# A change to a kernel

A Trainium2 kernel in Tile. Each change is traced through the code before it is run; then its result is given, and at the end why.

## The inputs

From the reference program:

~~~python
D_MODEL = 4096
BATCH = 1
SEQ = 256
DEPTH = 1
HD_A = 64
H_A = D_MODEL // 128
H_KV = H_A // 8
GROUP = H_A // H_KV
WIDTH_A = H_A * HD_A
WINDOW = 128
BLK = WINDOW
H_B = D_MODEL // 256
DK = 128
DV = 128
WIDTH_B = H_B * DV
CONV_K = 4
CHUNK = 64
C_CONV = 2 * H_B * DK + H_B * DV
EPS = 1e-6
SPLIT_SIZES = (WIDTH_A, H_KV * HD_A, H_KV * HD_A, WIDTH_A, C_CONV, WIDTH_B, H_B, H_B, D_MODEL, D_MODEL)
N_IN = 2 * WIDTH_A + 2 * H_KV * HD_A + C_CONV + WIDTH_B + 2 * H_B + 2 * D_MODEL
kernel_name = 'hybrid_swa_sink_alibi_gated_deltanet_gated_merge'
_drawn_inputs = setup_inputs
def setup_inputs(seed: int = 0) -> dict:
    key = jax.random.key(seed)
    ks = jax.random.split(key, 13)
    f32 = jnp.float32
    x = jax.random.normal(ks[0], (BATCH, SEQ, D_MODEL), f32)
    pre_norm_g = 1.0 + 0.02 * jax.random.normal(ks[1], (DEPTH, D_MODEL), f32)
    w_in = jax.random.normal(ks[2], (DEPTH, D_MODEL, N_IN), f32) * (D_MODEL ** -0.5)
    sinks = jax.random.normal(ks[3], (DEPTH, H_A), f32)
    conv_w = jax.random.normal(ks[4], (DEPTH, CONV_K, C_CONV), f32) * (CONV_K ** -0.5)
    a_log = jnp.log(jax.random.uniform(ks[5], (DEPTH, H_B), f32, 1.0, 16.0))
    dt = jnp.exp(jax.random.uniform(ks[6], (DEPTH, H_B), f32, math.log(1e-3), math.log(1e-1)))
    dt_bias = dt + jnp.log(-jnp.expm1(-dt))
    gdn_norm_g = 1.0 + 0.02 * jax.random.normal(ks[7], (DEPTH, DV), f32)
    w_pa = jax.random.normal(ks[8], (DEPTH, WIDTH_A, D_MODEL), f32) * (WIDTH_A ** -0.5)
    w_pb = jax.random.normal(ks[9], (DEPTH, WIDTH_B, D_MODEL), f32) * (WIDTH_B ** -0.5)
    w_o = jax.random.normal(ks[10], (DEPTH, D_MODEL, D_MODEL), f32) * (D_MODEL ** -0.5)
    post_norm_g = 1.0 + 0.02 * jax.random.normal(ks[11], (DEPTH, D_MODEL), f32)
    return {'x': x, 'pre_norm_g': pre_norm_g, 'w_in': w_in, 'sinks': sinks, 'conv_w': conv_w,
            'a_log': a_log, 'dt_bias': dt_bias, 'gdn_norm_g': gdn_norm_g, 'w_pa': w_pa,
            'w_pb': w_pb, 'w_o': w_o, 'post_norm_g': post_norm_g}
def setup_inputs(seed=0):
    import zlib
    import numpy as np
    out = dict(_drawn_inputs(seed))
    spreads = {}
    factors = {}
    for name, (base, spread) in spreads.items():
        noise = np.random.default_rng([zlib.crc32(name.encode()), seed]).standard_normal(out[name].shape)
        drawn = base * np.exp(spread * noise) if base else spread * noise
        out[name] = jnp.asarray(drawn.astype(out[name].dtype))
    for name, factor in factors.items():
        out[name] = (out[name] * factor).astype(out[name].dtype)
    return out
~~~

## The kernel

This version passes the check below.

~~~python
from contextlib import ExitStack
import concourse.bass as bass
import concourse.tile as tile
from concourse import mybir
from concourse.masks import make_identity
from concourse._compat import with_exitstack
F32 = mybir.dt.float32
F32R = mybir.dt.float32r
AF = mybir.ActivationFunctionType
ALU = mybir.AluOpType
AX = mybir.AxisListType
PSUM = bass.MemoryType.PSUM
P = 128
T = 256
D = 4096
KT = D // P
WIDTH = 2048
KTB = WIDTH // P
H_A = 32
HD = 64
H_B = 16
EPS = 1e-6
LO, HI = 6, 14
BUDGET = 1.5
FINAL = 40
WARM = 11
WARM2 = 5
PL = 4
PB = 6
Y1 = 2
Y2 = 2
Y3 = 9
NEG = -1e30
OFF_QA = 0
OFF_KVA = 2048
OFF_ZA = 2560
OFF_QB = 4608
OFF_KB = 6656
OFF_VB = 8704
OFF_ZB = 10752
OFF_BA = 12800
OFF_GA = 12832
OFF_GB = 16928
def last(ap, n):
    return ap.unsqueeze(2).broadcast_to([ap.shape[0], ap.shape[1], n])
def mid(ap, n):
    return ap.unsqueeze(1).broadcast_to([ap.shape[0], n, ap.shape[1]])
@with_exitstack
def tile_hybrid_mixer(
    ctx: ExitStack,
    tc: tile.TileContext,
    x: bass.AP,
    pre_g: bass.AP,
    w_in: bass.AP,
    sinks: bass.AP,
    conv_w: bass.AP,
    a_log: bass.AP,
    dt_bias: bass.AP,
    gdn_g: bass.AP,
    w_pa: bass.AP,
    w_pb: bass.AP,
    w_o: bass.AP,
    post_g: bass.AP,
    out: bass.AP,
):
    nc = tc.nc
    V, S, G, PE = nc.vector, nc.scalar, nc.gpsimd, nc.tensor
    cp = ctx.enter_context(tc.tile_pool(name="consts", bufs=1, side="left"))
    wp = ctx.enter_context(tc.tile_pool(name="weights", bufs=3, side="left"))
    ev = ctx.enter_context(tc.tile_pool(name="evac", bufs=4, side="left"))
    mp = ctx.enter_context(tc.tile_pool(name="psmain", bufs=5, space=PSUM))
    sp = ctx.enter_context(tc.tile_pool(name="psside", bufs=3, space=PSUM))
    dp = ctx.enter_context(tc.tile_pool(name="scratch", bufs=1, space=bass.MemoryType.DRAM))
    hpool = tc.tile_pool(name="hpool", bufs=1, side="right")
    hp = hpool.__enter__()
    hT = hp.tile([P, KT, 512], F32R, name="hT")
    gbpool = tc.tile_pool(name="gbpool", bufs=1, side="right")
    gbp = gbpool.__enter__()
    gb = gbp.tile([P, KTB, T], F32, name="gb")
    ident = cp.tile([P, P], F32, name="ident")
    make_identity(nc, ident)
    ones = cp.tile([P, P], F32, name="ones")
    G.memset(ones, 1.0)
    sgt = cp.tile([P, P], F32, name="sgt")
    G.affine_select(out=sgt, in_=ones, pattern=[[-1, P]], compare_op=ALU.is_gt, fill=0.0, base=0, channel_multiplier=1)
    triu = cp.tile([P, P], F32, name="triu")
    G.affine_select(out=triu, in_=ones, pattern=[[1, P]], compare_op=ALU.is_ge, fill=0.0, base=0, channel_multiplier=-1)
    xinit = cp.tile([P, 256], F32, name="xinit")
    G.memset(xinit, 0.0)
    for m in range(4):
        G.memset(xinit[32 * m:32 * m + 32, 8 * m:256:33], 1.0)
    dm = cp.tile([P, 3, P], F32, name="dm")
    G.iota(dm[:, 1], pattern=[[1, P]], base=0, channel_multiplier=-1, allow_small_or_imprecise_dtypes=True)
    G.affine_select(out=dm[:, 0], in_=dm[:, 1], pattern=[[-1, P]], compare_op=ALU.is_ge, fill=NEG, base=0, channel_multiplier=1)
    G.affine_select(out=dm[:, 2], in_=dm[:, 1], pattern=[[-1, P]], compare_op=ALU.is_ge, fill=NEG, base=0, channel_multiplier=1)
    G.iota(dm[:, 1], pattern=[[1, P]], base=-P, channel_multiplier=-1, allow_small_or_imprecise_dtypes=True)
    G.affine_select(out=dm[:, 1], in_=dm[:, 1], pattern=[[1, P]], compare_op=ALU.is_gt, fill=NEG, base=0, channel_multiplier=-1)
    R = cp.tile([P, T], F32, name="R")
    rstd = cp.tile([P, 2], F32, name="rstd")
    cw = cp.tile([P, 192], F32, name="cw")
    beta = cp.tile([P, 2, H_B], F32, name="beta")
    gl = cp.tile([P, 2, H_B], F32, name="gl")
    egc = cp.tile([P, H_B], F32, name="egc")
    negc = cp.tile([P, H_B], F32, name="negc")
    etail = cp.tile([P, H_B], F32, name="etail")
    gdg = cp.tile([P, 1], F32, name="gdg")
    sink = cp.tile([P, H_A], F32, name="sink")
    pgT = cp.tile([P, KT], F32, name="pgT")
    ghi = cp.tile([P, 2, H_B], F32R, name="ghi")
    glo = cp.tile([P, 2, H_B], F32R, name="glo")
    sgr = cp.tile([P, P], F32R, name="sgr")
    S.copy(sgr, sgt)
    mhalf = cp.tile([P, 8], F32, name="mhalf")
    G.memset(mhalf, -0.5)
    phalf = cp.tile([P, 8], F32, name="phalf")
    G.memset(phalf, 0.5)
    chains = []
    def spawn(chain):
        n = next(chain, None)
        if n is not None:
            chains.append([chain, n - 1])
    def advance(entry):
        if entry[1] > 0:
            entry[1] -= 1
            return True
        n = next(entry[0], None)
        if n is None:
            return False
        entry[1] = n - 1
        return True
    def tick():
        for entry in list(chains):
            if not advance(entry):
                chains.remove(entry)
    def drain():
        while chains:
            tick()
    def urgent(level):
        return tc.high_priority(offset=1000000 * level)
    newest = [None]
    heads = [None]
    unit = [0]
    def split(raw):
        hi = wp.tile([P, 2, 512], F32R, name="hi")
        lo = wp.tile([P, 2, 512], F32R, name="lo")
        with urgent(2):
            S.copy(hi, raw)
            newest[0] = V.tensor_tensor(lo, raw, hi.bitcast(F32), op=ALU.subtract).ins
        return hi, lo
    def split_first(raw, kt):
        hi = wp.tile([P, 2, 512], F32R, name="hi")
        lo = wp.tile([P, 2, 512], F32R, name="lo")
        with urgent(2):
            for i in range(2):
                x_part(0, kt + i)
                if kt + i == 1:
                    for _ in range(WARM2):
                        PE.transpose(warm[:, 0:P], ident, ident)
                with tc.issue_after(lead[0]):
                    lead[0] = S.copy(hi[:, i], raw[:, i]).ins
                with tc.issue_after(lead[1]):
                    lead[1] = V.tensor_tensor(lo[:, i], raw[:, i], hi[:, i].bitcast(F32), op=ALU.subtract).ins
        return hi, lo
    def load(w, k4, cols, pieces=1):
        raw = wp.tile([P, 4, 512], F32, name="raw")
        src = w[k4 * 512:(k4 + 1) * 512, cols].rearrange("(k p) n -> p k n", p=P)
        n = 4 // pieces
        for i in range(pieces):
            nc.sync.dma_start(raw[:, i * n:i * n + n], src[:, i * n:i * n + n])
            if pieces == 4 and i == 0:
                x_half(1)
        return raw
    def gemm(w, col0, mov, nkt, first=False):
        ps = [mp.tile([P, 512], F32, name="mm") for _ in range(4)]
        for k4 in range(nkt // 4):
            raw = load(w, k4, slice(col0, col0 + 512), (4, 2)[k4] if first and k4 < 2 else 1)
            if first:
                x_load(k4 + 1)
            if first and k4 == 0:
                parts = [split_first(raw[:, 2 * u:2 * u + 2], 2 * u) for u in range(2)]
            for u in range(2):
                if first and k4 == 0:
                    hi, lo = parts[u]
                elif first and k4 < PL:
                    i = 4 * k4 + 2 * u - 3
                    with tc.issue_after(x_ins[i][0]), tc.issue_after(x_ins[i][1]):
                        hi, lo = split(raw[:, 2 * u:2 * u + 2])
                else:
                    hi, lo = split(raw[:, 2 * u:2 * u + 2])
                order = [(nt, kk) for nt in range(4) for kk in range(2)]
                if first and k4 == 0:
                    order = [(nt, kk) for kk in range(2) for nt in range(4)]
                for nt, kk in order:
                    c = slice(nt * P, nt * P + P)
                    kt = 4 * k4 + 2 * u + kk
                    m = mov(kt)
                    if kt == nkt - 1:
                        PE.matmul(ps[nt][:, T:512], lo[:, kk, c], m[:, 0:T], start=False, stop=False, skip_group_check=True)
                        PE.matmul(ps[nt], hi[:, kk, c], m, start=False, stop=True, skip_group_check=True)
                    else:
                        PE.matmul(ps[nt], hi[:, kk, c], m, start=(kt == 0), stop=False, skip_group_check=True)
                        heads[0] = PE.matmul(ps[nt][:, T:512], lo[:, kk, c], m[:, 0:T], start=False, stop=False, skip_group_check=True).ins
                unit[0] = 2 * k4 + u
                tick()
        return ps
    def fold(dst, ps):
        with urgent(1):
            cr = ev.tile([P, T], F32, name="cr")
            S.copy(cr, ps[:, T:512])
            if dst is None:
                V.tensor_tensor(cr, ps[:, 0:T], cr, op=ALU.add)
            else:
                S.copy(dst, ps[:, 0:T])
                V.tensor_tensor(dst, dst, cr, op=ALU.add)
        return cr
    def scale_tokens(ap):
        V.tensor_tensor(ap, ap, mid(R, ap.shape[1]), op=ALU.mult)
    def movh(kt):
        return hT[:, kt]
    wpool = tc.tile_pool(name="delta", bufs=1, side="right")
    ws = wpool.__enter__()
    def side(shape=(4, P)):
        t = sp.tile([P, 512], F32, name="sd")
        return t.rearrange("p (a b) -> p a b", a=shape[0])
    gbf = gb.rearrange("p a b -> p (a b)")
    bar = gbf[:, 0:1024].rearrange("p (a b) -> p a b", a=KT)
    bt = gbf[0:64, 1024:1536]
    bah = []
    ssq = ws.tile([P, 2, 8], F32, name="ssq")
    al = ws.tile([P, H_B], F32, name="al")
    db = ws.tile([P, H_B], F32, name="db")
    xtags = ["kT", "c4", "c4", "qT", "vn", "w", "o", "B"]
    xt = {}
    def x_load(p):
        if p > 7:
            return
        xt[p] = ws.tile([P, 2, 512], F32, name=f"xt{p}", tag=xtags[p], bufs=2 if xtags[p] == "c4" else 1)
        src = x[:, p * 512:(p + 1) * 512].rearrange("(c p) n -> p c n", p=P)
        if p:
            nc.sync.dma_start(xt[p], src)
        else:
            x_half(0)
    def x_half(j):
        cs = slice(256 * j, 256 * j + 256)
        nc.sync.dma_start(xt[0][:, :, cs], x[:, cs].rearrange("(c p) n -> p c n", p=P))
    def x_part(p, j):
        kt = 4 * p + j
        pt = sp.tile([P, 512], F32, name="sd")
        with urgent(2), ExitStack() as es:
            for l in lead:
                es.enter_context(tc.issue_after(l))
            for c in range(2):
                PE.transpose(pt[:, c * P:(c + 1) * P], xt[p][:, c, j * P:(j + 1) * P], ident)
            ih = S.mul(hT[:, kt, 0:T], pt[:, 0:T], pgT[:, kt:kt + 1]).ins
            il = V.scalar_tensor_tensor(hT[:, kt, T:512], pt[:, 0:T], pgT[:, kt:kt + 1], hT[:, kt, 0:T].bitcast(F32), op0=ALU.mult, op1=ALU.subtract).ins
        if p:
            x_ins.append((ih, il))
        else:
            lead[:] = [ih, il]
    lead = []
    x_ins = []
    def x_squares(p):
        jk = ws.tile([P, 4, P], F32, name="jk")
        with tc.issue_after(x_ins[-1][0]):
            S.activation(jk, xt[p][:, 0].rearrange("p (a b) -> p a b", a=4), AF.Square, accum_out=ssq[:, 0, p:p + 1])
        jk2 = ws.tile([P, 4, P], F32, name="mt", bufs=2)
        xv = xt[p][:, 1].rearrange("p (a b) -> p a b", a=4)
        with tc.issue_after(x_ins[-1][1]):
            V.scalar_tensor_tensor(jk2, xv, 1.0, xv, op0=ALU.mult, op1=ALU.mult, accum_out=ssq[:, 1, p:p + 1])
    def row_scale():
        ms = ws.tile([P, 2], F32, name="ms")
        V.tensor_reduce(ms, ssq, axis=AX.X, op=ALU.add)
        V.tensor_scalar(ms, ms, 1.0 / D, EPS, op0=ALU.mult, op1=ALU.add)
        G.tensor_tensor(rstd, ms, mhalf[:, 0:2], op=ALU.pow)
        pt = sp.tile([P, 512], F32, name="sd")
        for c in range(2):
            rb = ws.tile([P, P], F32, name="rb", bufs=2)
            V.tensor_scalar(rb, ones, rstd[:, c:c + 1], None, op0=ALU.mult)
            PE.matmul(pt[:, c * P:(c + 1) * P], rb, ident, start=True, stop=True)
        V.tensor_copy(R, pt[:, 0:T])
    warm = sp.tile([P, 512], F32, name="sd")
    def start_chain():
        nc.sync.dma_start(pgT, pre_g)
        x_load(0)
        with urgent(3):
            for i in range(WARM):
                t = PE.transpose(warm[:, 0:P], ident, ident)
        lead[:] = [t.ins]
        yield 1
        for p in range(1, 8):
            lead[:] = [heads[0]] if p < PL else []
            x_part(p, 0)
            x_part(p, 1)
            yield 1
            lead[:] = [heads[0]] if p < PL else []
            x_part(p, 2)
            x_part(p, 3)
            if p == PB:
                nc.sync.dma_start(bar, w_in[:, OFF_BA:OFF_BA + 32].rearrange("(k p) n -> p k n", p=P))
                nc.sync.dma_start(cw, conv_w)
                nc.sync.dma_start(al, a_log[0, :].partition_broadcast(P))
                nc.sync.dma_start(db, dt_bias[0, :].partition_broadcast(P))
                nc.sync.dma_start(sink, sinks[0, :].partition_broadcast(P))
                nc.sync.dma_start(gdg, gdn_g)
            if p >= 3:
                x_squares(p - 3)
            if p < 7:
                yield 1
        for p in range(5, 8):
            x_squares(p)
        row_scale()
        yield Y1
        for i in range(2):
            b = ws.tile([P, 16, 64], F32R, name=f"bah{i}", tag=("dec", "blx")[i])
            with tc.issue_after(newest[0]):
                S.copy(b[:, :, 0:32], bar[:, 16 * i:16 * i + 16])
                V.tensor_tensor(b[:, :, 32:64], bar[:, 16 * i:16 * i + 16], b[:, :, 0:32].bitcast(F32), op=ALU.subtract)
            bah.append(b)
        yield Y2
        ps = sp.tile([P, 512], F32, name="sd")
        for kt in range(KT):
            PE.matmul(ps[0:64], bah[kt // 16][:, kt % 16], hT[:, kt], start=(kt == 0), stop=(kt == KT - 1))
        S.copy(bt, ps[0:64])
        yield 2
        pt = sp.tile([P, 512], F32, name="sd")
        for c in range(4):
            PE.transpose(pt[:, c * 64:(c + 1) * 64], bt[:, c * P:(c + 1) * P], ident[0:64, 0:64])
        ab4 = ws.tile([P, 4, 64], F32, name="pr")
        V.tensor_copy(ab4.rearrange("p a b -> p (a b)"), pt[:, 0:256])
        ab = ws.tile([P, 2, 32], F32, name="ab")
        V.tensor_tensor(ab, ab4[:, 2:4, 0:32], ab4[:, 0:2, 32:64], op=ALU.add)
        V.tensor_tensor(ab, ab, ab4[:, 2:4, 32:64], op=ALU.add)
        V.tensor_tensor(ab, ab, ab4[:, 0:2, 0:32], op=ALU.add)
        V.tensor_tensor(ab, ab, last(rstd, 32), op=ALU.mult)
        S.activation(beta, ab[:, :, 0:16], AF.Sigmoid)
        z = ws.tile([P, 2, H_B], F32, name="z")
        V.tensor_tensor(z, ab[:, :, 16:32], mid(db, 2), op=ALU.add)
        e = ws.tile([P, 2, H_B], F32, name="e")
        V.scalar_tensor_tensor(e, z, -1.0, z, op0=ALU.mult, op1=ALU.min)
        S.activation(e, e, AF.Exp)
        S.activation(al, al, AF.Exp)
        t = ws.tile([P, 2, H_B], F32, name="t")
        V.tensor_scalar(t, e, 2.0, None, op0=ALU.add)
        V.reciprocal(t, t)
        V.tensor_tensor(t, t, e, op=ALU.mult)
        t2 = ws.tile([P, 2, H_B], F32, name="t2")
        V.tensor_tensor(t2, t, t, op=ALU.mult)
        acc = ws.tile([P, 2, H_B], F32, name="acc")
        V.tensor_scalar(acc, t2, 2.0 / 17, 2.0 / 15, op0=ALU.mult, op1=ALU.add)
        for n in (13, 11, 9, 7, 5, 3, 1):
            V.tensor_tensor(acc, acc, t2, op=ALU.mult)
            V.tensor_scalar(acc, acc, 2.0 / n, None, op0=ALU.add)
        V.tensor_tensor(acc, acc, t, op=ALU.mult)
        V.scalar_tensor_tensor(acc, z, 0.0, acc, op0=ALU.max, op1=ALU.add)
        V.scalar_tensor_tensor(gl, acc, -1.0, mid(al, 2), op0=ALU.mult, op1=ALU.mult)
        V.tensor_copy(ghi, gl)
        V.tensor_tensor(glo, gl, ghi.bitcast(F32), op=ALU.subtract)
        yield 11
        pt = sp.tile([P, 512], F32, name="sd")
        PE.matmul(pt[:, 0:H_B], triu, gl[:, 1], start=True, stop=True)
        PE.matmul(pt[:, H_B:2 * H_B], sgt, gl[:, 0], start=True, stop=True)
        S.activation(egc, pt[:, 0:H_B], AF.Exp)
        S.activation(etail, pt[:, H_B:2 * H_B], AF.Exp)
        V.tensor_scalar(negc, egc, -1.0, None, op0=ALU.mult)
    cin = ws.tile([P, 4, 260], F32, name="cin")
    V.memset(cin[:, :, 0:4], 0.0)
    xd = ws.tile([P, 2, 4, P], F32, name="xd")
    G.memset(xd, 0.0)
    def conv_silu(ps, tbase, dst):
        for nt in range(4):
            fold(cin[:, nt, 4:260], ps[nt])
        scale_tokens(cin[:, :, 4:260])
        for nt in range(4):
            for j in range(4):
                w = cw[:, j * 48 + tbase + nt:j * 48 + tbase + nt + 1]
                src = cin[:, nt, 1 + j:1 + j + T]
                if j == 0:
                    S.mul(dst[:, nt], src, w)
                else:
                    V.scalar_tensor_tensor(dst[:, nt], src, w, dst[:, nt], op0=ALU.mult, op1=ALU.add)
        sg = ws.tile([P, 4, T], F32, name="sg")
        S.activation(sg, dst, AF.Sigmoid)
        V.tensor_tensor(dst, dst, sg, op=ALU.mult)
    def gate_silu(ps, dst, pool):
        for nt in range(4):
            fold(dst[:, nt], ps[nt])
        scale_tokens(dst)
        sg = pool.tile([P, 4, T], F32, name="sg")
        S.activation(sg, dst, AF.Sigmoid)
        V.tensor_tensor(dst, dst, sg, op=ALU.mult)
    def keys_chain(st, ps):
        h0 = st["h0"]
        kT = ws.tile([P, 4, T], F32, name="kT")
        st["kT"] = kT
        conv_silu(ps, 16 + h0, kT)
        yield 4
        dec = ws.tile([P, 2, 4, P], F32, name="dec")
        st["dec"] = dec
        for ch in range(2):
            gms = []
            for part in (ghi, glo):
                gm = ws.tile([P, 4, P], F32R, name="gm", tag="mt", bufs=2)
                V.tensor_tensor(gm, mid(triu, 4), last(part[:, ch, h0:h0 + 4].bitcast(F32), P), op=ALU.mult)
                gms.append(gm.rearrange("p a b -> p (a b)"))
            yield 2 if h0 or ch else Y3
            pt = sp.tile([P, 512], F32, name="sd")
            PE.matmul(pt, sgr, gms[0], start=True, stop=False)
            PE.matmul(pt, sgr, gms[1], start=False, stop=True)
            S.activation(dec[:, ch], pt.rearrange("p (a b) -> p a b", a=4), AF.Exp)
            G.affine_select(out=dec[:, ch], in_=dec[:, ch], pattern=[[0, 4], [1, P]], compare_op=ALU.is_ge, fill=0.0, base=0, channel_multiplier=-1)
        yield 1
        B = ws.tile([P, 2, 4, P], F32, name="B")
        k2 = ws.tile([P, 2, 4], F32, name="k2")
        brk = ws.tile([P, 2, 4], F32, name="brk")
        nk = ws.tile([P, 2, 4], F32, name="nk")
        st["brk"], st["nk"] = brk, nk
        for ch in range(2):
            cs = slice(ch * P, ch * P + P)
            pt = side()
            for h in range(4):
                PE.matmul(pt[:, h], kT[:, h, cs], kT[:, h, cs], start=True, stop=True)
            jk = ws.tile([P, 4, P], F32, name="jk")
            for h in range(4):
                V.scalar_tensor_tensor(jk[:, h], pt[:, h], 1.0, ident, op0=ALU.mult, op1=ALU.mult, accum_out=k2[:, ch, h:h + 1])
            V.tensor_scalar(k2[:, ch], k2[:, ch], EPS, None, op0=ALU.add)
            V.reciprocal(brk[:, ch], k2[:, ch])
            V.tensor_tensor(brk[:, ch], brk[:, ch], beta[:, ch, h0:h0 + 4], op=ALU.mult)
            for h in range(4):
                V.scalar_tensor_tensor(B[:, ch, h], pt[:, h], brk[:, ch, h:h + 1], dec[:, ch, h], op0=ALU.mult, op1=ALU.mult)
            yield 1
        G.tensor_tensor(nk.rearrange("p a b -> p (a b)"), k2.rearrange("p a b -> p (a b)"), phalf, op=ALU.pow)
        d1 = dp.tile([4, 8, 32, 32], F32, name="d1", bufs=2)
        Bv = B.rearrange("p a b c -> p (a b) c")
        for j in range(4):
            js = slice(32 * j, 32 * j + 32)
            nc.sync.dma_start(d1[j].rearrange("n a b -> a n b"), Bv[js, :, js])
        bl = ws.tile([P, 1024], F32, name="blx")
        for m in range(4):
            nc.sync.dma_start(bl[32 * m:32 * m + 32], d1.rearrange("j n a b -> (j n) (a b)"))
        yield 2
        V.memset(bl[:, 0:1024:33], -1.0)
        bl3 = bl.rearrange("p (a b) -> p b a", b=32)
        xs = ws.tile([P, 256], F32, name="xs")
        V.tensor_copy(xs, xinit)
        xs3 = xs.rearrange("p (a b) -> p a b", b=32)
        spent = 0.0
        for i in range(1, 32):
            pr = ws.tile([P, 8, 32], F32, name="pr")
            with tc.issue_after(newest[0]):
                V.tensor_tensor(pr[:, :, 0:i + 1], xs3[:, :, 0:i + 1], mid(bl3[:, i, 0:i + 1], 8), op=ALU.mult)
                V.tensor_reduce(xs3[:, :, i], pr[:, :, 0:i + 1], axis=AX.X, op=ALU.add, negate=True)
            spent += 0.38 + 0.017 * i
            if spent > BUDGET:
                spent = 0.0
                yield 1
                while i < FINAL and not LO <= unit[0] <= HI:
                    yield 1
        d2 = dp.tile([4, 8, 32, 32], F32, name="d2", bufs=2)
        d2f = d2.rearrange("j n a b -> (j n) (a b)")
        for m in range(4):
            nc.sync.dma_start(d2f[:, 256 * m:256 * m + 256], xs[32 * m:32 * m + 32])
        xdv = xd.rearrange("p a b c -> p (a b) c")
        for j in range(4):
            js = slice(32 * j, 32 * j + 32)
            nc.sync.dma_start(xdv[js, :, js], d2[j].rearrange("n a b -> a n b"))
        for j in range(4):
            G.memset(Bv[32 * j:32 * j + 32, :, 0:32 * j + 32], 0.0)
        yield 3
        X = ws.tile([P, 2, 4, P], F32, name="blx")
        st["X"] = X
        mt, cur, yd = [], [], []
        for ch in range(2):
            y = ws.tile([P, 4, P], F32, name="yd", tag="mt", bufs=2)
            V.transpose(y.rearrange("p a b -> p (a b)"), xd[:, ch].rearrange("p a b -> p (a b)"))
            yd.append(y)
        yield 5
        for ch in range(2):
            pt = side()
            for h in range(4):
                PE.matmul(pt[:, h], B[:, ch, h], yd[ch][:, h], start=True, stop=True)
            m = ws.tile([P, 4, P], F32, name="mt", bufs=2)
            S.copy(m, pt)
            mt.append(m)
            cur.append(xd[:, ch])
        yield 2
        vv = ws.tile([P, 2, 4, P], F32, name="vv", tag="o")
        for r in range(3):
            for ch in range(2):
                pt = side()
                for h in range(4):
                    PE.matmul(pt[:, h], mt[ch][:, h], cur[ch][:, h], start=True, stop=True)
                cur[ch] = vv[:, ch] if r < 2 else X[:, ch]
                V.tensor_tensor(cur[ch], xd[:, ch], pt, op=ALU.subtract)
            yield 2
        st["X ready"] = True
    def values_chain(st, ps):
        h0, kT, nk, brk = st["h0"], st["kT"], st["nk"], st["brk"]
        vT = ws.tile([P, 4, T], F32, name="c4", bufs=2)
        conv_silu(ps, 32 + h0, vT)
        yield 9
        vn = ws.tile([P, 2, 4, P], F32, name="vn")
        for ch in range(2):
            pt = side()
            for h in range(4):
                PE.transpose(pt[:, h], vT[:, h, ch * P:ch * P + P], ident)
            V.tensor_tensor(vn[:, ch], pt, last(nk[:, ch], P), op=ALU.mult)
        kk = ws.tile([P, 4, P], F32, name="kt", tag="jk")
        pt = side()
        for h in range(4):
            PE.transpose(pt[:, h], kT[:, h, 0:P], ident)
        V.tensor_tensor(kk, pt, last(etail[:, h0:h0 + 4], P), op=ALU.mult)
        yield 2
        while "X ready" not in st:
            yield 1
        X = st["X"]
        w = ws.tile([P, 2, 4, P], F32, name="w")
        pt = side()
        for h in range(4):
            PE.matmul(pt[:, h], X[:, 0, h], vn[:, 0, h], start=True, stop=True)
        V.tensor_tensor(w[:, 0], pt, last(brk[:, 0], P), op=ALU.mult)
        yield 2
        s1 = ws.tile([P, 4, P], F32, name="st")
        pt = side()
        for h in range(4):
            PE.matmul(pt[:, h], kk[:, h], w[:, 0, h], start=True, stop=True)
        S.copy(s1, pt)
        yield 2
        pt = side()
        for h in range(4):
            PE.matmul(pt[:, h], kT[:, h, P:T], s1[:, h], start=True, stop=True)
        for h in range(4):
            V.scalar_tensor_tensor(vn[:, 1, h], pt[:, h], negc[:, h0 + h:h0 + h + 1], vn[:, 1, h], op0=ALU.mult, op1=ALU.add)
        yield 2
        pt = side()
        for h in range(4):
            PE.matmul(pt[:, h], X[:, 1, h], vn[:, 1, h], start=True, stop=True)
        V.tensor_tensor(w[:, 1], pt, last(brk[:, 1], P), op=ALU.mult)
        st["w"], st["s1"] = w, s1
        yield 1
        st["w ready"] = True
    def queries_chain(st, ps):
        h0, kT, dec = st["h0"], st["kT"], st["dec"]
        qT = ws.tile([P, 4, T], F32, name="qT")
        conv_silu(ps, h0, qT)
        yield 7
        q2 = ws.tile([P, 2, 4], F32, name="q2")
        for ch in range(2):
            cs = slice(ch * P, ch * P + P)
            pt = side()
            for h in range(4):
                PE.transpose(pt[:, h], qT[:, h, cs], ident)
            jk = ws.tile([P, 4, P], F32, name="jk")
            for h in range(4):
                S.activation(jk[:, h], pt[:, h], AF.Square, accum_out=q2[:, ch, h:h + 1])
            pt = side()
            for h in range(4):
                PE.matmul(pt[:, h], kT[:, h, cs], qT[:, h, cs], start=True, stop=True)
            V.tensor_tensor(dec[:, ch], dec[:, ch], pt, op=ALU.mult)
            yield 1
        yield 1
        while "w ready" not in st:
            yield 1
        w, s1 = st["w"], st["s1"]
        o = ws.tile([P, 2, 4, P], F32, name="o")
        st["o"] = o
        o2 = ws.tile([P, 2, 4], F32, name="o2")
        f = ws.tile([P, 2, 4], F32, name="f")
        for ch in range(2):
            if ch == 1:
                pq = side()
                for h in range(4):
                    PE.matmul(pq[:, h], qT[:, h, P:T], s1[:, h], start=True, stop=True)
                V.tensor_tensor(o[:, 1], pq, last(egc[:, h0:h0 + 4], P), op=ALU.mult)
            pt = side()
            for h in range(4):
                PE.matmul(pt[:, h], dec[:, ch, h], w[:, ch, h], start=True, stop=True)
            if ch == 0:
                S.copy(o[:, 0], pt)
            else:
                V.tensor_tensor(o[:, 1], o[:, 1], pt, op=ALU.add)
            jk = ws.tile([P, 4, P], F32, name="jk")
            for h in range(4):
                S.activation(jk[:, h], o[:, ch, h], AF.Square, accum_out=o2[:, ch, h:h + 1])
            yield 1
        V.tensor_scalar(q2, q2, P * EPS, P * EPS * EPS, op0=ALU.mult, op1=ALU.add)
        V.scalar_tensor_tensor(o2, o2, 1.0 / P, q2, op0=ALU.mult, op1=ALU.add)
        G.tensor_tensor(f.rearrange("p a b -> p (a b)"), o2.rearrange("p a b -> p (a b)"), mhalf, op=ALU.pow)
        for ch in range(2):
            V.tensor_tensor(o[:, ch], o[:, ch], last(f[:, ch], P), op=ALU.mult)
        yield 3
        st["o ready"] = True
    def output_chain(st, ps):
        h0 = st["h0"]
        gz = ws.tile([P, 4, T], F32, name="c4", bufs=2)
        gate_silu(ps, gz, ws)
        yield 3
        while "o ready" not in st:
            yield 1
        o = st["o"]
        for hh in range(2):
            pt = side((2, T))
            for h in range(2):
                for ch in range(2):
                    PE.transpose(pt[:, h, ch * P:ch * P + P], o[:, ch, 2 * hh + h], ident)
            s = slice(2 * hh, 2 * hh + 2)
            V.scalar_tensor_tensor(gb[:, h0 + 2 * hh:h0 + 2 * hh + 2], pt, gdg, gz[:, s], op0=ALU.mult, op1=ALU.mult)
    spawn(start_chain())
    for gi in range(4):
        st = {"h0": 4 * gi}
        for chain, off in ((keys_chain, OFF_KB), (values_chain, OFF_VB), (queries_chain, OFF_QB), (output_chain, OFF_ZB)):
            ps = gemm(w_in, off + 512 * gi, movh, KT, first=(gi == 0 and off == OFF_KB))
            spawn(chain(st, ps))
    def split_gated(src, dst):
        for k in range(0, KTB, 4):
            S.copy(dst[:, k:k + 4, 0:T], src[:, k:k + 4])
            V.tensor_tensor(dst[:, k:k + 4, T:512], src[:, k:k + 4], dst[:, k:k + 4, 0:T].bitcast(F32), op=ALU.subtract)
    def gate(ps, dst):
        for nt in range(4):
            fold(dst[:, nt], ps[nt])
        scale_tokens(dst)
        S.activation(dst, dst, AF.Sigmoid)
    ps = gemm(w_in, OFF_GB, movh, KT)
    drain()
    wpool.__exit__(None, None, None)
    mpool = tc.tile_pool(name="mpool", bufs=1, side="left")
    mm_ = mpool.__enter__()
    m = [mm_.tile([P, 4, T], F32, name=f"m{c}") for c in range(8)]
    gate(ps, m[0])
    gspool = tc.tile_pool(name="gbsplit", bufs=1, side="right")
    gsp = gspool.__enter__()
    gbs = gsp.tile([P, KTB, 512], F32R, name="gbs")
    split_gated(gb, gbs)
    for c in range(1, 8):
        gate(gemm(w_in, OFF_GB + 512 * c, movh, KT), m[c])
    for c in range(8):
        ps = gemm(w_pb, 512 * c, lambda kt: gbs[:, kt], KTB)
        for nt in range(4):
            y = fold(None, ps[nt])
            with urgent(1):
                V.tensor_tensor(m[c][:, nt], m[c][:, nt], y, op=ALU.mult)
    gspool.__exit__(None, None, None)
    gbpool.__exit__(None, None, None)
    gapool = tc.tile_pool(name="gapool", bufs=1, side="right")
    gap = gapool.__enter__()
    ga = gap.tile([P, KTB, T], F32, name="ga")
    apool = tc.tile_pool(name="attn", bufs=1, side="right")
    ap = apool.__enter__()
    kv = ap.tile([P, 4, T], F32, name="kv")
    kx = ap.tile([P, 2, T], F32, name="kx")
    vt = ap.tile([P, 2, T], F32, name="vt")
    def kv_chain(ps):
        for nt in range(4):
            fold(kv[:, nt], ps[nt])
        scale_tokens(kv)
        nc.sync.dma_start(kx[0:64], kv[64:128, 0:2])
        nc.sync.dma_start(kx[64:128], kv[0:64, 0:2])
        yield 3
        pt = side((2, T))
        for c in range(2):
            for t in range(2):
                PE.transpose(pt[:, c, t * P:t * P + P], kv[:, 2 + t, c * P:c * P + P], ident)
        S.copy(vt, pt)
    def za_chain(st, ps):
        gz = ap.tile([P, 4, T], F32, name="gz")
        st["gz"] = gz
        gate_silu(ps, gz, ap)
        yield 1
    def qa_chain(st, ps):
        q = ap.tile([P, 4, T], F32, name="q")
        for nt in range(4):
            fold(q[:, nt], ps[nt])
        scale_tokens(q)
        yield 2
        st["q"] = q
        for nt in range(4):
            spawn(heads_chain(st, nt))
            yield 3
    def heads_chain(st, nt):
        g, q, gz = st["g"], st["q"], st["gz"]
        hs = slice(8 * g + 2 * nt, 8 * g + 2 * nt + 2)
        s = ap.tile([P, 2, 384], F32, name="s", bufs=2)
        for par in range(2):
            rows = slice(64 * par, 64 * par + 64)
            ks = (kv if par == g % 2 else kx)[rows, g // 2]
            pt = sp.tile([P, 512], F32, name="sd")
            PE.matmul(pt[:, 0:P], q[rows, nt, 0:P], ks[:, 0:P], start=True, stop=True)
            PE.matmul(pt[:, P:384], q[rows, nt, P:T], ks, start=True, stop=True)
            slope = 2.0 ** (-8.0 * (8 * g + 2 * nt + par + 1) / H_A)
            V.scalar_tensor_tensor(s[:, par], dm.rearrange("p a b -> p (a b)"), 8.0 * slope, pt[:, 0:384], op0=ALU.mult, op1=ALU.add)
        nm = ap.tile([P, 2, 2], F32, name="nm", bufs=2)
        sm = ap.tile([P, 2, 2], F32, name="sm", bufs=2)
        es = ap.tile([P, 2, 2], F32, name="es", bufs=2)
        V.tensor_reduce(nm[:, 0], s[:, :, 0:P], axis=AX.X, op=ALU.max)
        V.tensor_reduce(nm[:, 1], s[:, :, P:384], axis=AX.X, op=ALU.max)
        V.scalar_tensor_tensor(nm, nm, HD ** -0.5, mid(sink[:, hs], 2), op0=ALU.mult, op1=ALU.max)
        V.tensor_scalar(nm, nm, -1.0, None, op0=ALU.mult)
        V.tensor_tensor(es, nm, mid(sink[:, hs], 2), op=ALU.add)
        S.activation(es, es, AF.Exp)
        for par in range(2):
            for b, cs in ((0, slice(0, P)), (1, slice(P, 384))):
                S.activation(s[:, par, cs], s[:, par, cs], AF.Exp, bias=nm[:, b, par:par + 1], scale=HD ** -0.5, accum_out=sm[:, b, par:par + 1])
        V.tensor_tensor(sm, sm, es, op=ALU.add)
        V.reciprocal(sm, sm)
        V.tensor_tensor(s[:, :, 0:P], s[:, :, 0:P], last(sm[:, 0], P), op=ALU.mult)
        V.tensor_tensor(s[:, :, P:384], s[:, :, P:384], last(sm[:, 1], T), op=ALU.mult)
        yield 5
        pT = []
        for par in range(2):
            pt = sp.tile([P, 512], F32, name="sd")
            for j in range(3):
                PE.transpose(pt[:, j * P:j * P + P], s[:, par, j * P:j * P + P], ident)
            t = ap.tile([P, 384], F32, name="pT", bufs=2)
            S.copy(t, pt[:, 0:384])
            pT.append(t)
        yield 2
        po = sp.tile([P, 512], F32, name="sd")
        vg = slice(64 * g, 64 * g + 64)
        for par in range(2):
            rows = slice(64 * par, 64 * par + 64)
            PE.matmul(po[rows, 0:T], vt[:, 0, vg], pT[par][:, 0:T], start=True, stop=False, skip_group_check=True)
            PE.matmul(po[rows, P:T], vt[:, 1, vg], pT[par][:, T:384], start=False, stop=True, skip_group_check=True)
        V.tensor_tensor(ga[:, 4 * g + nt], po[:, 0:T], gz[:, nt], op=ALU.mult)
        yield 1
    spawn(kv_chain(gemm(w_in, OFF_KVA, movh, KT)))
    for g in range(4):
        st = {"g": g}
        spawn(za_chain(st, gemm(w_in, OFF_ZA + 512 * g, movh, KT)))
        spawn(qa_chain(st, gemm(w_in, OFF_QA + 512 * g, movh, KT)))
    ps = gemm(w_in, OFF_GA, movh, KT)
    drain()
    apool.__exit__(None, None, None)
    aspool = tc.tile_pool(name="gasplit", bufs=1, side="right")
    asp = aspool.__enter__()
    gas = asp.tile([P, KTB, 512], F32R, name="gas")
    sa = [asp.tile([P, 4, T], F32, name="sa")]
    gate(ps, sa[0])
    split_gated(ga, gas)
    for c in range(1, 8):
        sa.append(ga[:, 4 * (c % 4):4 * (c % 4) + 4])
    def merge(c):
        ps = gemm(w_pa, 512 * c, lambda kt: gas[:, kt], KTB)
        for nt in range(4):
            y = fold(None, ps[nt])
            with urgent(1):
                V.tensor_tensor(y, y, sa[c][:, nt], op=ALU.mult)
                V.tensor_tensor(m[c][:, nt], m[c][:, nt], y, op=ALU.add)
    for c in range(1, 8):
        gate(gemm(w_in, OFF_GA + 512 * c, movh, KT), sa[c])
        merge(c - 1)
    merge(7)
    aspool.__exit__(None, None, None)
    gapool.__exit__(None, None, None)
    hpool.__exit__(None, None, None)
    mspool = tc.tile_pool(name="msplit", bufs=1, side="right")
    msp = mspool.__enter__()
    ms = [msp.tile([P, 4, 512], F32R, name=f"ms{c}") for c in range(8)]
    for c in range(8):
        S.copy(ms[c][:, :, 0:T], m[c])
        V.tensor_tensor(ms[c][:, :, T:512], m[c], ms[c][:, :, 0:T].bitcast(F32), op=ALU.subtract)
    mpool.__exit__(None, None, None)
    op_ = ctx.enter_context(tc.tile_pool(name="outp", bufs=1, side="left"))
    u = op_.tile([P, 2, D], F32, name="u")
    xr = op_.tile([P, 2, D], F32, name="xr")
    pg = op_.tile([P, D], F32, name="pg")
    so = op_.tile([P, 2, 8], F32, name="so")
    def out_mm(ps, t, kt, hi, lo):
        mt = ms[kt // 4][:, kt % 4]
        ts = slice(t * P, t * P + P)
        tl = slice(T + t * P, T + t * P + P)
        PE.matmul(ps[t], mt[:, ts], hi, start=(kt == 0), stop=False)
        PE.matmul(ps[t], mt[:, ts], lo, start=False, stop=False)
        PE.matmul(ps[t], mt[:, tl], hi, start=False, stop=(kt == KT - 1))
    def out_chunk(ps, t, ec):
        cs = slice(512 * ec, 512 * ec + 512)
        with urgent(1):
            jk = op_.tile([P, 512], F32, name="jk")
            S.activation(jk, ps[t], AF.Square, accum_out=so[:, t, ec:ec + 1])
            V.tensor_tensor(u[:, t, cs], ps[t], pg[:, cs], op=ALU.mult)
    def finish(t):
        sr = op_.tile([P, 1], F32, name="sr", bufs=2)
        ro = op_.tile([P, 1], F32, name="ro", bufs=2)
        with urgent(2):
            V.tensor_reduce(sr, so[:, t], axis=AX.X, op=ALU.add)
            V.tensor_scalar(sr, sr, 1.0 / D, EPS, op0=ALU.mult, op1=ALU.add)
            G.tensor_tensor(ro, sr, mhalf[:, 0:1], op=ALU.pow)
        for j in range(8):
            cs = slice(512 * j, 512 * j + 512)
            V.scalar_tensor_tensor(u[:, t, cs], u[:, t, cs], ro, xr[:, t, cs], op0=ALU.mult, op1=ALU.add)
            (nc.sync, nc.scalar)[j % 2].dma_start(out[t * P:(t + 1) * P, cs], u[:, t, cs])
    HELD = 6
    for ec in range(8):
        es_ = slice(512 * ec, 512 * ec + 512)
        ps = [mp.tile([P, 512], F32, name="mm") for _ in range(2)]
        held = []
        for k4 in range(8):
            raw = load(w_o, k4, es_)
            for uu in range(2):
                hi, lo = split(raw[:, 2 * uu:2 * uu + 2])
                for kk in range(2):
                    kt = 4 * k4 + 2 * uu + kk
                    if ec == 7 and kt >= KT - HELD:
                        held.append((kt, hi[:, kk], lo[:, kk]))
                        continue
                    for t in range(2):
                        out_mm(ps, t, kt, hi[:, kk], lo[:, kk])
        if ec == 0:
            nc.sync.dma_start(pg, post_g[0, :].partition_broadcast(P))
        for t in range(2):
            if ec % 4 == 0:
                cs = slice(512 * ec, 512 * ec + 2048)
                nc.sync.dma_start(xr[:, t, cs], x[t * P:(t + 1) * P, cs])
            for args in held:
                out_mm(ps, t, *args)
            out_chunk(ps, t, ec)
            if ec == 7:
                finish(t)
    mspool.__exit__(None, None, None)
_SHAPES = {
    "x": (T, D),
    "pre_norm_g": (P, KT),
    "w_in": (D, 21024),
    "sinks": (1, H_A),
    "conv_w": (P, 192),
    "a_log": (1, H_B),
    "dt_bias": (1, H_B),
    "gdn_norm_g": (P, 1),
    "w_pa": (WIDTH, D),
    "w_pb": (WIDTH, D),
    "w_o": (D, D),
    "post_norm_g": (1, D),
}
def kernel(**inputs):
    import numpy as _np
    import concourse.bacc as _bacc
    import concourse.tile as _tile
    from concourse import mybir as _mybir
    from concourse.bass_utils import run_bass_kernel_spmd as _run
    nc = _bacc.Bacc("TRN2", target_bir_lowering=False, num_devices=1)
    arrays, args = {}, []
    for name, shape in _SHAPES.items():
        a = _np.asarray(inputs[name])
        if name in ("pre_norm_g", "conv_w"):
            a = a.reshape(shape[::-1]).T
        a = _np.ascontiguousarray(a).reshape(shape)
        arrays[f"in_{name}_dram"] = a
        args.append(nc.dram_tensor(f"in_{name}_dram", a.shape, _mybir.dt.from_np(a.dtype), kind="ExternalInput").ap())
    args.append(nc.dram_tensor("out_0_dram", (T, D), _mybir.dt.float32, kind="ExternalOutput").ap())
    with _tile.TileContext(nc) as tc:
        tile_hybrid_mixer(tc, *args)
    r = _run(nc, [arrays], core_ids=[0])
    return _np.asarray(r.results[0]["out_0_dram"]).reshape(1, T, D)
~~~

## The check

Each version is built for the chip and then run in the instruction-level simulator with its race detector on. The run must end, and the outputs must be finite and agree with the reference within bounds. A version can fail by a data race, a semaphore race, a deadlock, NaN or inf, wrong values, a read of memory that it has not written, or a refusal by the build. The simulator fills memory that was never written with NaN and refuses most reads of bytes that still belong to an earlier tile. Tile gives a tile its slot at its first write; tiles of one tag take their slots in the order in which the code first writes them, while other ready work may be reordered; a deadlock over slots is found when the kernel is built. The race detector takes semaphore waits and drains, with what follows from them, as order. Queue order serves between TensorE's matmuls and transposes, except in the row-tile case below; on another engine it does not order a compute instruction's write after an earlier compute instruction's read, whatever the distance. It also counts as data races, when nothing orders them, two engines on one PSUM bank and 32-partition quadrant, reads included; two matmuls from different row tiles of one tiling mode into one bank and quadrant; and two Pool instructions in which different Q7 cores both read or both write the same 16 partitions, the cores being counted from each operand's start partition. A wait on an engine's compute instruction covers its earlier compute instructions. Most reads of SBUF or PSUM bytes last written under another tensor's name are refused, padding included.

## Change 1, to the kernel above

~~~diff
--- before.py
+++ after.py
@@ -27,7 +27,8 @@
 WARM2 = 5
 PL = 4
 PB = 6
-Y1 = 2
+Y0 = 1
+Y1 = 3
 Y2 = 2
 Y3 = 9
 NEG = -1e30
@@ -138,13 +139,15 @@
     def urgent(level):
         return tc.high_priority(offset=1000000 * level)
     newest = [None]
+    newest_hi = [None]
+    newest_load = [None]
     heads = [None]
     unit = [0]
     def split(raw):
         hi = wp.tile([P, 2, 512], F32R, name="hi")
         lo = wp.tile([P, 2, 512], F32R, name="lo")
         with urgent(2):
-            S.copy(hi, raw)
+            newest_hi[0] = S.copy(hi, raw).ins
             newest[0] = V.tensor_tensor(lo, raw, hi.bitcast(F32), op=ALU.subtract).ins
         return hi, lo
     def split_first(raw, kt):
@@ -166,7 +169,7 @@
         src = w[k4 * 512:(k4 + 1) * 512, cols].rearrange("(k p) n -> p k n", p=P)
         n = 4 // pieces
         for i in range(pieces):
-            nc.sync.dma_start(raw[:, i * n:i * n + n], src[:, i * n:i * n + n])
+            newest_load[0] = nc.sync.dma_start(raw[:, i * n:i * n + n], src[:, i * n:i * n + n]).ins
             if pieces == 4 and i == 0:
                 x_half(1)
         return raw
@@ -295,24 +298,25 @@
             lead[:] = [heads[0]] if p < PL else []
             x_part(p, 2)
             x_part(p, 3)
-            if p == PB:
-                nc.sync.dma_start(bar, w_in[:, OFF_BA:OFF_BA + 32].rearrange("(k p) n -> p k n", p=P))
-                nc.sync.dma_start(cw, conv_w)
-                nc.sync.dma_start(al, a_log[0, :].partition_broadcast(P))
-                nc.sync.dma_start(db, dt_bias[0, :].partition_broadcast(P))
-                nc.sync.dma_start(sink, sinks[0, :].partition_broadcast(P))
-                nc.sync.dma_start(gdg, gdn_g)
             if p >= 3:
                 x_squares(p - 3)
             if p < 7:
                 yield 1
         for p in range(5, 8):
             x_squares(p)
+        yield Y0
+        with tc.issue_after(newest_load[0]):
+            nc.sync.dma_start(bar, w_in[:, OFF_BA:OFF_BA + 32].rearrange("(k p) n -> p k n", p=P))
+            nc.sync.dma_start(cw, conv_w)
+            nc.sync.dma_start(al, a_log[0, :].partition_broadcast(P))
+            nc.sync.dma_start(db, dt_bias[0, :].partition_broadcast(P))
+            nc.sync.dma_start(sink, sinks[0, :].partition_broadcast(P))
+            nc.sync.dma_start(gdg, gdn_g)
         row_scale()
         yield Y1
         for i in range(2):
             b = ws.tile([P, 16, 64], F32R, name=f"bah{i}", tag=("dec", "blx")[i])
-            with tc.issue_after(newest[0]):
+            with tc.issue_after(newest[0]), tc.issue_after(newest_hi[0]):
                 S.copy(b[:, :, 0:32], bar[:, 16 * i:16 * i + 16])
                 V.tensor_tensor(b[:, :, 32:64], bar[:, 16 * i:16 * i + 16], b[:, :, 0:32].bitcast(F32), op=ALU.subtract)
             bah.append(b)
@@ -494,10 +498,11 @@
             yield 2
         st["X ready"] = True
     def values_chain(st, ps):
-        h0, kT, nk, brk = st["h0"], st["kT"], st["nk"], st["brk"]
+        h0, kT = st["h0"], st["kT"]
         vT = ws.tile([P, 4, T], F32, name="c4", bufs=2)
         conv_silu(ps, 32 + h0, vT)
         yield 9
+        nk, brk = st["nk"], st["brk"]
         vn = ws.tile([P, 2, 4, P], F32, name="vn")
         for ch in range(2):
             pt = side()
~~~

### Trace

1. The hunks in order.
 - Constants: `Y0 = 1` is new and `Y1` goes from 2 to 3.
 - `newest_hi` and `newest_load` are new Python cells. `split` records its `S.copy` instruction in the first.
 - `load` records its last sync DMA in the second.
 - In `start_chain`, six small DMAs (into `bar`, `cw`, `al`, `db`, `sink`, `gdg`) move from p == 6 to a point after all squares, behind `yield Y0` and under `issue_after(newest_load[0])`.
 - The `bah` copies (tags "dec" and "blx") gain a second `issue_after`.
 - `values_chain` reads `st["nk"]` and `st["brk"]` after `yield 9` instead of at its start.

2. Tick rule. `spawn` runs a chain to its first yield n and stores n - 1. `advance` lowers a positive count, otherwise it runs the next piece. A piece ending in `yield n` at tick t therefore resumes at tick t + n. `gemm` with nkt = 32 calls `tick()` once per (k4, u), so 8 x 2 = 16 ticks. The first gemm makes ticks 1 to 16, the second 17 to 32.

3. `start_chain`, first trips. It is spawned before the gemm and stops at `yield 1`, count 0. Tick 1 runs `x_part(1, 0)` and `x_part(1, 1)`, and tick 2 runs parts 2 and 3 of p = 1. In general p runs at ticks 2p - 1 and 2p. The middle trip p = 4 uses ticks 7 and 8, and the last trip p = 7 uses 13 and 14. `if p < 7` skips the yield there, so the squares 5 to 7 are also traced at tick 14.

4. The tail before the change: `row_scale` at 14, `yield 2`, `bah` at 16, `yield Y2` (2), the `bah` matmuls and `S.copy(bt, ...)` at 18, `yield 2`, then the transposes, `beta`, `gl`, `ghi` and `glo` at 20.

5. The tail after the change: `yield Y0` at 14; DMAs and `row_scale()` at 15; `yield Y1` (3), so `bah` at 18; `yield Y2`, so the matmuls at 20; `yield 2`, so `V.tensor_copy(ghi, gl)` and the write of `glo` at 22. The tail shifts by two ticks.

6. Do the moved DMAs still precede their readers? `conv_silu` reads `cw` and `R` when `keys_chain` is spawned, which is after tick 16. Both are written by code of tick 15, so Tile sees write then read. `bar` is read at 18. `al` and `db` are read at 22, `gdg` and `sink` much later. These all close.

7. Could the new `issue_after` edges form a cycle? At tick 15 `newest_load[0]` is the `raw` load of k4 = 7, traced before the DMAs. At tick 18 `newest_hi[0]` and `newest[0]` are instructions of the second gemm's latest split, also traced before the copies. The edges point backwards in trace order and bind only instructions on the same engine. That `raw` load waits on earlier slots of three buffers, whose readers are earlier splits, none of which needs `bar`. No cycle appears.

8. Slots of "dec" and "blx". `bah0` and `bah1` are first written at 18 and read by matmuls at 20. The later `dec` tile gets its first write from `S.activation(dec[:, ch], ...)` after `yield Y3`, and `bl` is later still. The order of first writes per tag stays `bah` then user. Nothing breaks.

9. Does `keys_chain` still come after the writes of `ghi` and `glo`? It is spawned after tick 16, runs `conv_silu` and stops at `yield 4`, count 3. Ticks 17, 18 and 19 lower the count to 0, and tick 20 resumes it. The next code creates `dec`, then for ch = 0 and `part in (ghi, glo)` runs `V.tensor_tensor(gm, mid(triu, 4), last(part[:, ch, h0:h0 + 4].bitcast(F32), P), op=ALU.mult)`. The `yield 2 if h0 or ch else Y3` stands only after both multiplications, so Y3 = 9 does not delay these reads.

10. Before the change, both pieces fell on tick 20, and `tick` walks `list(chains)` with `start_chain` first, so `ghi` was written before it was read. After it, tick 20 runs the `bah` matmuls for `start_chain`, then the reads of `ghi[:, 0, 0:4]` and `glo[:, 0, 0:4]` in `keys_chain`. The only writes, `V.tensor_copy(ghi, gl)` and `V.tensor_tensor(glo, gl, ...)`, come at tick 22.

11. Can anything else give those bytes a value? `ghi` and `glo` are in the bufs=1 pool `consts`, each created once, with no memset and no other writer. Tile draws dependencies from trace order: the read sees no earlier write, and the later write becomes a write-after-read that must follow it. Scheduling cannot repair this. The tile even lacks a slot at the read, since the slot comes with the first write. The fault is certain on every schedule.

12. The next trip, ch = 1, reads `ghi[:, 1]` at 20 + 9 = 29, after the writes. `beta`, written at 22, is read in the B piece at 29 + 2 + 1 = 32, so that is in order. Only the first `gm` pair is affected.

13. Moved `nk` and `brk` read: `keys_chain` sets both at tick 32, after `start_chain` and before `values_chain` is spawned. Reading the dictionary after `yield 9`, at tick 41, returns the same tiles. No fault. `egc`, `negc` and `etail` are written at 22 + 11 = 33, and `etail` is read at 41.

14. Weighing. The DMAs, the added order edges and the moved dictionary read hold. The two-tick shift puts the first multiplications on `ghi` and `glo` ahead of their only writers. The first failure should be a read of never written memory. NaN spreading through `dec` would be a consequence, and a refusal of the slotless read at build is a less likely label for the same fault.

Verdict before the run: it reads memory that it has not written, or goes out of bounds (chance of passing: 3 in 100).

### Result

The version read memory that it had not written, or went out of bounds.

~~~text
RuntimeError: Attempt to read data for sbuf tensor ghi_120 (id: 25) accessed memory that's uninitialized
~~~

## Trying a fix

Steps 9 to 11 found this fault: `ghi_120` in the message is the tile `ghi`, multiplied into `gm` at tick 20, while its only writer runs at tick 22. The repair tried here is to start the first group's `gm` piece no earlier than tick 22, without taking back the wait in `Y1`.

~~~diff
--- before.py
+++ after.py
@@ -398,5 +398,5 @@
         st["kT"] = kT
         conv_silu(ps, 16 + h0, kT)
-        yield 4
+        yield 4 if h0 else 6
         dec = ws.tile([P, 2, 4, P], F32, name="dec")
         st["dec"] = dec
~~~

The first `keys_chain` now resumes at tick 22, after `start_chain`, which stands earlier in `chains`, so `ghi` and `glo` are written first. `B`, `brk` and `nk` start at tick 34, still before `values_chain` reads them at 41. The solve starts at 38 instead of 36, but the `LO` to `HI` window holds its second piece to 39 either way, so later ticks stay. The remaining risk is a fault in the moved DMAs or added edges. Chance of passing: 90 in 100.

The patched version passed the check.

The run confirms the cure: the first `gm` pieces now follow the writes of `ghi` and `glo`, and no second fault shows; the patched version was not run on a chip. The patch gives up two ticks of the first group's early start. One phrase is loose to the point of error: "holds its second piece to 39 either way"; from 38 the plain `yield 1` gives 39. By the count, `Y1` lowered to 1 would mend it too (not run), but shortens the change's wait.

## Why change 1 failed

The deciding rule is this: Tile takes dependencies from traced order, so a write traced later cannot feed an earlier read. Before the change, the two pieces met on tick 20 and the place of `start_chain` at the front of `chains` protected the read.

The fault would stand on a chip too: by the code, `gm` for chunk 0 of the first head group would be built from leftover SBUF bytes, giving wrong decays (not run).

The trace in hindsight. The forecast before the first run was right. Steps 9 and 10 decided it, and the counts they rest on hold. The result settles the doubt in step 14: the build gave a program, and the simulator refused the read. Step 13 found no fault in the moved `nk` and `brk` reads. In the patched version that move becomes necessary: the two tiles enter `st` at tick 34, after `values_chain` is spawned behind tick 32.

To carry over. When a change alters yield counts in Python generator chains that share tiles, recount for each reader chain the tick of its first read against the writer's tick, list order in a tie included. Check which side of each yield the read stands on.
